# A change to a kernel

A Trainium2 kernel in raw Bass. Each change is traced through the code before it is run; then its result is given, and at the end why.

## The inputs

From the reference program:

~~~python
D_MODEL = 1024
BATCH = 1
SEQ = 1024
DEPTH = 1
N_META = 16
GLA_WIDTH = D_MODEL // 2
GLA_HEADS = 4
GLA_DV = GLA_WIDTH // GLA_HEADS
GLA_DK = GLA_DV // 2
GLA_QK = GLA_HEADS * GLA_DK
GATE_RANK = 16
GATE_NORM = 16.0
CHUNK = 64
SUB = 16
CONV_CH = D_MODEL - GLA_WIDTH
CONV_K = 3
D_FF = 4 * D_MODEL
EPS = 1e-6
PROJ_SIZES = (GLA_QK, GLA_QK, GLA_WIDTH, GLA_WIDTH, GATE_RANK, CONV_CH, CONV_CH, CONV_CH)
PROJ_WIDTH = 2 * GLA_QK + 2 * GLA_WIDTH + GATE_RANK + 3 * CONV_CH
_first_inputs = first_inputs
_narrow_inputs = first_inputs
HEAD_DIM = 64
W_FOX = (D_MODEL * 3 // 8) // HEAD_DIM * HEAD_DIM
N_HEADS_FOX = W_FOX // HEAD_DIM
CONV_CH_2 = D_MODEL // 4
W_DIL = D_MODEL - W_FOX - CONV_CH_2
N_HEADS_DIL = W_DIL // HEAD_DIM
DILATION_PAIRS = ((128, 1), (512, 4), (2048, 16))
CONV_K_2 = 31
FFN_CONV_K = 3
D_FF_2 = ((8 * D_MODEL // 3 + 127) // 128) * 128
Q_BLOCK = 128
OFF_QA = 0
OFF_KA = OFF_QA + W_FOX
OFF_VA = OFF_KA + W_FOX
OFF_FA = OFF_VA + W_FOX
def setup_inputs(seed=0):
    out = dict(first_inputs(seed))
    for name, value in second_inputs(seed + 1).items():
        if name != "x":
            out[name + "_2"] = value
    for name, value in third_inputs(seed + 2).items():
        if name != "x":
            out[name + "_3"] = value
    return out
def setup_inputs(seed=0):
    import zlib
    import numpy as np
    out = dict(_drawn_inputs(seed))
    spreads = {}
    factors = {'norm1_pre_3': 3.638, 'norm1_post_3': 3.91, 'b_pool_3': 3.636}
    for name, (base, spread) in spreads.items():
        noise = np.random.default_rng([zlib.crc32(name.encode()), seed]).standard_normal(out[name].shape)
        drawn = base * np.exp(spread * noise) if base else spread * noise
        out[name] = jnp.asarray(drawn.astype(out[name].dtype))
    for name, factor in factors.items():
        out[name] = (out[name] * factor).astype(out[name].dtype)
    return out
~~~

## The kernel

This version passes the check below. Parts that the changes do not touch are left out, as marked.

~~~python
from contextlib import ExitStack
import numpy as np
import concourse.bass as bass
from concourse import mybir
F = mybir.dt.float32
R = mybir.dt.float32r
BF = mybir.dt.bfloat16
U8 = mybir.dt.uint8
ALU = mybir.AluOpType
ACT = mybir.ActivationFunctionType
AX = mybir.AxisListType
MUL, ADD, SUB, MAX, MIN = ALU.mult, ALU.add, ALU.subtract, ALU.max, ALU.min
P = 128
S = 1024
NMETA = 16
# ... lines 16 to 22 stand in the diff
assert len(EARLY) + len(ROW_AT) == 44
LEVELS = (64, 32, 16, 8, 4, 2, 1)
# ... lines 25 to 28 left out
    at = 0
# ... lines 30 to 39 left out
    def __init__(self, sem, step=1):
        self.sem, self.step, self.n, self.at = sem, step, 0, {}
    def inc(self, *names):
        self.n += self.step
        for name in names:
            assert self.at.get(name, self.n) == self.n, name
            self.at[name] = self.n
        return self.sem, self.step
    def __call__(self, name):
        return self.sem, self.at[name]
    def now(self):
        return self.sem, self.n
# ... lines 52 to 54 left out
    def wait_ge(self, sem, value):
        if value > self.passed.get(sem.name, 0):
            self.passed[sem.name] = value
            self.e.wait_ge(sem, value)
# ... lines 59 to 69 left out
def half(hf):
    return slice(512 * hf, 512 * hf + 512)
def blk(c):
    return slice(P * c, P * c + P)
def stream(d):
    wl = [("gr", d["w_gr"], True)]
    def plan(name, ap, split=True):
        wl.append((name, ap, split))
    def mlp(up, dn, name_up, name_dn, sizes, pairs=False, aux=(), aux_at=()):
# ... lines 79 to 103 left out
    for m in range(4):
        plan(f"cc{m}", d["w_in"][16 + m])
        plan(f"cx{m}", d["w_in"][20 + m])
# ... lines 107 to 113 stand in the diff
    plan("fa", d["w_fa"])
    for n, m in (("vb", 15), ("qb", 9), ("kb", 12), ("va", 6), ("qa", 0), ("ka", 3)):
# ... lines 116 to 122 left out
    mlp("w_up2", "w_down2", "fup", "fdn", [2] + [4] * 5, pairs=True,
        aux=[(f"b{f}", d["w_in3"][f] if f < 12 else d["w_fc1"][f - 12]) for f in range(4, 44)], aux_at=ROW_AT)
# ... lines 125 to 147 left out
def sub(ap, li):
    w, lo = (2 * LEVELS[li], LEVELS[li]) if li < 7 else (2, li - 7)
# ... lines 150 to 182 left out
def build(nc, d, out):
    ctx = ExitStack()
    with ctx:
# ... lines 186 to 188 left out
        XO, HO = base, base + 32768
        GO = HO + 65536
        WO = GO + 65536
        RO = WO + 24576
        TO = RO + 4096
        CO = TO + 12288
        def at(name, off, shape, dt=F):
            return nc.alloc_sbuf_tensor_at(name, list(shape), dt, offset=off)
# ... lines 197 to 203 left out
        def unit(name, region, n, shape, dt=F):
            return at(name, region + 4096 * n, shape, dt)
        X = at("X", XO, [P, 8, S])
        HH, HL = at("HH", HO, [P, 8, S], R), at("HL", HO + 32768, [P, 8, S], R)
        GH, GL = at("GH", GO, [P, 8, S], R), at("GL", GO + 32768, [P, 8, S], R)
# ... lines 209 to 211 left out
        RT = at("RT", RO, [P, S])
        T = [at(f"T{i}", TO + 4096 * i, [P, S]) for i in range(3)]
        ps = [ctx.enter_context(nc.psum_tensor(f"ps{i}", [P, 1024], F)) for i in range(3)]
        misc = ctx.enter_context(nc.psum_tensor("ps3", [P, 1024], F))
# ... lines 216 to 220 left out
        gprod = const("gprod", [P, 16])
# ... lines 222 to 239 left out
        def col(name, i=0, n=1):
            a, m = COLS[name]
            return cols[:, a + i:a + i + n]
# ... lines 243 to 272 left out
        FM, SRD = at("FM", HO + 15 * 4096 + 3456, [P, 2, 4, 2]), at("SRD", HO + 15 * 4096 + 3520, [P, 8])
        SRF = at("SRF", HO + 15 * 4096 + 3552, [P, 8])
# ... lines 275 to 300 left out
        so = GO + 12 * 4096
# ... lines 302 to 304 left out
        BST = at("BST", so + 10752, [P, 8, 6])
        MV = at("MV", so + 10752 + 192, [P, 8, 2])
# ... lines 307 to 312 stand in the diff
        vsc = nc.dram_tensor("vsc", (S, 384), F, kind="Internal").ap()
        msc = nc.dram_tensor("msc", (S, 36), F, kind="Internal").ap()
# ... lines 315 to 321 stand in the diff
        WX = at("WX", GO + 4 * 4096, [P, 1024], R)
        def whi_of(name):
# ... lines 324 to 329 left out
        def wlo_of(name):
            n = int(np.prod(wl[widx[name]][1].shape[1:]))
            return wlo[widx[name] % 4][:, 0:n]
# ... lines 333 to 338 stand in the diff
        def mlp_plan(up, dn, sizes):
            todo = [("up", 0, j) for j in range(sizes[0])]
            for g in range(len(sizes)):
                if g + 1 < len(sizes):
                    todo += [("up", g + 1, j) for j in range(sizes[g + 1])]
                todo += [("dn", g, m) for m in range(8)]
            return todo
        slot = {}
        names = ("pe_done", "act_done", "dve_done", "pool_done")
# ... lines 348 to 354 stand in the diff
        ZB = [(T[1], T[2], None)] + [(T[0], T[1], T[2])] * 3
# ... lines 356 to 384 left out
        def either(name):
            return po(name) if name in po.at else dv(name)
# ... lines 387 to 405 left out
        def tensor(e):
# ... lines 407 to 411 left out
            one, two = rms[:, 8:16], rms[:, 32:40]
            lent = []
            def lend(g):
                lent.append(turn[0] % 3)
                slot[g] = lent[0]
            def returned(g):
                held[lent.pop()] = g
            def take(g):
                if turn[0] % 3 in lent:
                    turn[0] += 1
                n = turn[0] % 3
                turn[0] += 1
                if held[n]:
                    q.wait_ge(*freed(held[n]))
                held[n], slot[g] = g, n
                return ps[n]
            def weights(name, nk, m=P):
                return (whi_of(name).rearrange("p (k m) -> p k m", k=nk), wlo_of(name).rearrange("p (k m) -> p k m", k=nk))
            def begin(name, hi, lo, toks, nk, k0=0, m=P, ks=None, between=None):
# ... lines 431 to 436 left out
                def step(n):
# ... lines 438 to 448 left out
                    first, last = k == ks[0], k == ks[-1]
# ... lines 450 to 459 left out
            def job(name, hi, lo, toks, nk, **more):
                step = begin(name, hi, lo, toks, nk, **more)
                for n in range(nk):
                    step(n)
            def halves(names, hi, lo, toks, nk, k0=0, between=None, along=False):
                parts = []
                for hf in range(2):
                    order = [(n, k) for k in range(nk) for n in range(len(names))] if along else [(n, k) for n in range(len(names)) for k in range(nk)]
                    for n, k in order:
                        if n == len(parts):
                            parts.append((take(names[n]),) + weights(names[n], nk))
                            q.wait_ge(*po("lo " + names[n]))
# ... lines 472 to 474 left out
                        for tok in toks(k0 + k, hf):
                            q.wait_ge(*tok)
                        e.matmul(o_[:, half(hf)], whi_[:, k, :], hi[k0 + k][:, half(hf)], start=k == 0, stop=False)
                        e.matmul(o_[:, half(hf)], whi_[:, k, :], lo[k0 + k][:, half(hf)], start=False, stop=False)
# ... lines 479 to 484 stand in the diff
                for b in range(4):
                    i = e.matmul(misc[:, at_ + b:at_ + b + 1], T[2][:, blk(4 * hf + b)], ones[:, 0:1], start=(b == 0), stop=True, skip_group_check=True)
                i.then_inc(*pe.inc(f"{n} ss{hf}"))
            def spread_half(n, hf, o_, *tok):
# ... lines 489 to 492 left out
                i.then_inc(*pe.inc(f"{n} sp{hf}"))
# ... lines 494 to 524 left out
            def sums(n, last, lastb=None):
                q.wait_ge(*last)
                for b in range(8):
                    i = e.matmul(misc[:, 512 + b:513 + b], T[2][:, blk(b)], ones[:, 0:1], start=(b == 0), stop=True, skip_group_check=True)
                i.then_inc(*pe.inc(n + " ss"))
                if lastb:
                    q.wait_ge(*lastb)
                    for b in range(8):
                        i = e.matmul(misc[:, 520 + b:521 + b], T[1][:, blk(b)], ones[:, 0:1], start=False, stop=True, skip_group_check=True)
                    i.then_inc(*pe.inc(n + " ssb"))
# ... lines 535 to 540 left out
            def spread_misc(g, r, *tok):
                for t in tok:
                    q.wait_ge(*t)
                for b in range(8):
                    i = e.transpose(misc[:, blk(b)], r[:, b:b + 1].broadcast_to([P, P]), ident[:])
                i.then_inc(*pe.inc(g))
# ... lines 547 to 553 left out
            hhs, hls = [HH[:, k, :] for k in range(8)], [HL[:, k, :] for k in range(8)]
# ... lines 555 to 658 left out
            rows = []
            def row(f):
                e.matmul(misc[:, f:f + 1], adat[:, f % 2, :], ones[:, 0:1], start=True, stop=True).then_inc(*pe.inc(f"row{f}"))
            def row_step(n):
                for f in rows:
                    if f == 0:
                        q.wait_ge(*ac("n2 rt"))
# ... lines 666 to 673 stand in the diff
                        spread_misc(norm + " sp", one, dv(norm + " r1"))
                n = 0
                for what, g, j in mlp_plan(up, dn, sizes):
# ... lines 677 to 684 left out
                    elif norm or g < len(sizes) - 1 or j < 6:
# ... lines 686 to 690 left out
                        else:
                            halves([f"{dn}{g}_5", f"{dn}{g}_6", f"{dn}{g}_7"], ghs, gls, lambda k, hf: [po(f"{up}lo{4 * g + k - s_}")], sizes[g], k0=s_, between=tail)
# ... lines 693 to 699 stand in the diff
            job("gg0", hhs, hls, h3, 8)
            q.wait_ge(*dv("mod"))
# ... lines 702 to 1016 left out
            for n_, (t_, tok) in enumerate(((T[2], dv("nf acc5 h1")), (T[1], ac("nf sq6 h1")), (T[0], ac("nf sq7 h1")))):
                q.wait_ge(*tok)
# ... lines 1019 to 1022 left out
        def scalar(e):
# ... lines 1024 to 1027 left out
            def highs(upto):
                while todo and widx[todo[0]] <= upto:
                    name = todo.pop(0)
                    q.wait_ge(*dma[f"w{widx[name] % 4}"](name))
                    if name == "fa1_1":
# ... lines 1033 to 1038 stand in the diff
                        q.wait_ge(*pe(ring[ridx[name] - 2]))
                    e.activation(whi_of(name), raw_of(name), ACT.Copy).then_inc(*ac.inc("hi " + name))
            def behind(name):
                highs(widx[name] + 2)
            def square(n, k, x, *tok):
                for t in tok:
                    q.wait_ge(*t)
                if k == 0:
                    e.activation(T[2][:], x, ACT.Square).then_inc(*ac.inc(f"{n} sq0"))
                else:
                    if k > 2:
                        q.wait_ge(*either(f"{n} acc{k - 2}"))
                    e.activation(T[(k - 1) % 2][:], x, ACT.Square).then_inc(*ac.inc(f"{n} sq{k}"))
# ... lines 1052 to 1055 left out
            def root(n, width, double=False):
                q.wait_ge(*pe(n + (" ssb" if double else " ss")))
                e.activation(rms[:, 0:8], misc[:, 512:520], ACT.Sqrt, scale=1.0 / width, bias=epsc[:]).then_inc(*ac.inc(n + " sd"))
                if double:
                    q.wait_ge(*dv(n + " s2"))
                    e.activation(rms[:, 16:24], rms[:, 16:24], ACT.Sqrt, scale=1.0 / width, bias=epsc[:]).then_inc(*ac.inc(n + " sd2"))
            def to_rt(n, *tok):
                for t in tok:
                    q.wait_ge(*t)
                q.wait_ge(*pe(n + " sp"))
                e.activation(RT[:], misc[:], ACT.Copy).then_inc(*ac.inc(n + " rt"))
# ... lines 1067 to 1073 left out
            def meta_out(name, dst, *tok):
# ... lines 1075 to 1077 left out
                e.activation(dst, misc[0:dst.shape[0], 512:512 + dst.shape[1]], ACT.Copy).then_inc(*ac.inc(name + " meta"))
            def logsig(n, zs, bias, o_abs, *tok):
# ... lines 1080 to 1083 left out
                e.activation(o_abs, o_abs, ACT.Exp, scale=-1.0).then_inc(*ac.inc(n + " exp"))
                q.wait_ge(*ac.now())
                e.activation(o_abs, o_abs, ACT.Ln, bias=onec[0:o_abs.shape[0], :]).then_inc(*ac.inc(n + " ln"))
            def turned(g, dst):
                q.wait_ge(*pe(g))
                return e.activation(dst, v3(ps[slot[g]][:], 8), ACT.Copy)
            def high(n, x, dst, *tok, scale=1.0):
# ... lines 1091 to 1096 stand in the diff
            q.wait_ge(*dma["meta"]("meta"))
            highs(1)
            for n in range(2):
                e.activation(SQM[:, :, n, :], XM[:], ACT.Square).then_inc(*ac.inc("sqm" if n else "sqm0"))
            q.wait_ge(*pe("meta ss"))
            e.activation(st[0:2 * NMETA, 0:1], misc[0:2 * NMETA, 0:1], ACT.Sqrt, scale=1.0 / 1024, bias=epsc[0:2 * NMETA, :]).then_inc(*ac.inc("meta sd"))
# ... lines 1103 to 1132 left out
            def fills(name, only=None):
                for x in FILL.get(name, ()):
# ... lines 1135 to 1149 left out
                    elif x[0] == "front":
                        o_ = ps[slot[f"o{a}"]]
                        s4 = st[:, 4 * (a % 2):4 * (a % 2) + 4]
# ... lines 1153 to 1180 left out
            for m in range(4):
# ... lines 1182 to 1192 left out
                e.activation(T[(8 + m) % 3][:], U[:, 2:], ACT.Copy, scale=col("conv1", 3 * m + 2)).then_inc(*ac.inc(f"c1 {m}"))
# ... lines 1194 to 1198 left out
            high("yh7", T[(8 + 3) % 3][:], Yhi[7], dv("yc3"), pe("o7"))
            e.activation(SC[:], col("c", 0, 8), ACT.Silu).then_inc(*ac.inc("sc"))
# ... lines 1201 to 1210 stand in the diff
                    q.wait_ge(*dv(f"{up}t{f}"))
                    if bias:
# ... lines 1213 to 1215 left out
                    if f >= 8:
                        q.wait_ge(*pe(f"{dn}{f // 4 - 2}_7"))
# ... lines 1218 to 1220 left out
                    e.activation(GH[:, sl, :], t[:], ACT.Copy).then_inc(*ac.inc(f"{up}hi{f}"))
                for what, g, j in mlp_plan(up, dn, sizes):
# ... lines 1223 to 1239 left out
                    else:
# ... lines 1241 to 1243 left out
                        if g == 0 and first_copy:
                            q.wait_ge(*pe(f"{dn}0_{j}"))
                            for t_ in first_copy[1](j):
                                q.wait_ge(*t_)
                            e.activation(X[:, j, :], ps[slot[f"{dn}0_{j}"]][:], ACT.Copy).then_inc(*ac.inc(f"{first_copy[0]} {j}", f"free {dn}0_{j}"))
# ... lines 1249 to 1252 left out
            def after_row(name):
                i = widx[name] + 1
# ... lines 1255 to 1265 stand in the diff
            behind("gv0")
            def gate(m):
# ... lines 1268 to 1271 left out
                e.activation(YC[:, m, :], UC[:, m, 30:], ACT.Identity, scale=col("conv2", 31 * m + 30), bias=col("conv2_b", m)).then_inc(*ac.inc(f"yc{m}"))
# ... lines 1273 to 1584 left out
        def vector(e):
            q = Waits(e)
            def tt(o, a, b, op, *names):
                e.tensor_tensor(o, a, b, op).then_inc(*dv.inc(*names))
            def stt(o, a, s_, b, op0, op1, *names):
                e.scalar_tensor_tensor(out=o, in0=a, scalar=s_, in1=b, op0=op0, op1=op1).then_inc(*dv.inc(*names))
# ... lines 1591 to 1595 left out
            def low(n, x, g, hi, dst):
                q.wait_ge(*ac(n.replace("hl", "hh")))
                e.scalar_tensor_tensor(out=dst, in0=x, scalar=g, in1=hi.bitcast(F), op0=MUL, op1=SUB).then_inc(*dv.inc(n))
            def square_sum(n, k):
                if k == 0:
                    return
                q.wait_ge(*ac(f"{n} sq{k}"))
                if k > 1:
                    q.wait_ge(*either(f"{n} acc{k - 1}"))
                e.tensor_tensor(T[2][:], T[2][:], T[(k - 1) % 2][:], ADD).then_inc(*dv.inc(f"{n} acc{k}"))
# ... lines 1606 to 1705 left out
            def fills(name, only=None):
                for x in FILL.get(name, ()):
# ... lines 1708 to 1738 left out
                    elif x[0] == "front":
                        s4 = st[:, 4 * (a % 2):4 * (a % 2) + 4]
# ... lines 1741 to 1792 left out
            def to_x(name, m, *names):
                q.wait_ge(*pe(name))
                tt(X[:, m, :], ps[slot[name]][:], X[:, m, :], ADD, "free " + name, *names)
# ... lines 1796 to 1817 stand in the diff
                    t = T[f % 3]
                    q.wait_ge(*pe(f"{up}{f}"))
                    if f > 2:
                        q.wait_ge(*po(f"{up}lo{f - 3}"))
# ... lines 1822 to 1829 left out
                for what, g, j in mlp_plan(up, dn, sizes):
# ... lines 1831 to 1833 left out
                    if what == "up":
# ... lines 1835 to 1841 left out
                        elif f == 2 and not norm:
                            q.wait_ge(*ac("nx rt"))
# ... lines 1844 to 1855 left out
                            on_last(j - 1)
                if norm:
# ... lines 1858 to 1867 stand in the diff
            q.wait_ge(*dv.now())
# ... lines 1869 to 1871 left out
            q.wait_ge(*ac("n3 rt"))
# ... lines 1873 to 2297 left out
        def gpsimd(e):
# ... lines 2299 to 2302 left out
            def lows(upto):
                while todo and widx[todo[0]] <= upto:
                    name = todo.pop(0)
                    q.wait_ge(*ac("hi " + name))
                    e.tensor_tensor(wlo_of(name), raw_of(name), whi_of(name).bitcast(F), SUB).then_inc(*po.inc("lo " + name))
            def behind(name):
                lows(widx[name] + 2)
            def tt(o, a, b, op, *names):
                e.tensor_tensor(o, a, b, op).then_inc(*po.inc(*names))
            def square_sum(n, k):
                q.wait_ge(*ac(f"{n} sq{k}"))
                if k > 1:
                    q.wait_ge(*either(f"{n} acc{k - 1}"))
                tt(T[2][:], T[2][:], T[(k - 1) % 2][:], ADD, f"{n} acc{k}")
            def low(n, x, hi, dst, tok):
                q.wait_ge(*tok)
                tt(dst, x, hi.bitcast(F), SUB, n)
# ... lines 2320 to 2339 left out
            for m in range(4):
                for n in ("cc", "cx", "cb"):
                    behind(f"{n}{m}")
                    for x in FILL.get(f"{n}{m}", ()):
                        if x[0] == "back":
                            c = x[1]
                            low(f"yl c{c}a", SGC[:, c % 2, 0:2], GH[:, 0:2, blk(c)], GH[:, 4:6, blk(c)], ac(f"yh c{c}"))
# ... lines 2347 to 2354 stand in the diff
                for t in tok:
                    q.wait_ge(*t)
                tt(w_, w_, vec.unsqueeze(2).broadcast_to([P, 8, P]), MUL, name)
            def mlp(up, dn, sizes, step=None, late=1):
                n = 0
                for what, g, j in mlp_plan(up, dn, sizes):
# ... lines 2361 to 2365 left out
                    if what == "up" and 4 * g + j >= late:
# ... lines 2367 to 2378 stand in the diff
                q.wait_ge(*dma[f"x{k}"]("spill1"))
# ... lines 2380 to 2485 left out
        def sync(e):
            q = Waits(e)
            w_todo = list(range(len(wl)))
            def load(sem_name, o, i, name):
                e.dma_start(o, i).then_inc(*dma[sem_name].inc(name))
            def loads(upto):
                while w_todo and w_todo[0] <= upto:
                    j = w_todo.pop(0)
                    name, ap, sp_ = wl[j]
                    if j >= 4:
                        n0, _, sp0 = wl[j - 4]
# ... lines 2497 to 2501 left out
            def behind(name):
                loads(widx[name] + 4)
# ... lines 2504 to 2558 left out
            q.wait_ge(*dv("c1 3"))
            for k in (6, 7):
# ... lines 2561 to 2577 stand in the diff
            q.wait_ge(*ac("vbT2"))
            load("vs", vsc.rearrange("(b p) c -> p b c", p=P), VB[:], "vs")
# ... lines 2580 to 2652 left out
        (pe, ac, dv, po), dma = counts(Draft)
# ... lines 2654 to 2656 left out
        (pe, ac, dv, po), dma = counts(Count)
# ... lines 2658 to 2696 left out
    a["w_ada"] = tiles(g["w_ada_3"])
# ... lines 2698 to 2782 left out
~~~

## The check

Each version is built for the chip and then run in the instruction-level simulator with its race detector on. The run must end, and the outputs must be finite and agree with the reference within bounds. A version can fail by a data race, a semaphore race, a deadlock, NaN or inf, wrong values, a read of memory that it has not written, or a refusal by the build. The simulator fills memory that was never written with NaN and refuses most reads of bytes that still belong to an earlier tile. The race detector takes semaphore waits and drains, with what follows from them, as order. Queue order serves between TensorE's matmuls and transposes, except in the row-tile case below; on another engine it does not order a compute instruction's write after an earlier compute instruction's read, whatever the distance. It also counts as data races, when nothing orders them, two engines on one PSUM bank and 32-partition quadrant, reads included; two matmuls from different row tiles of one tiling mode into one bank and quadrant; and two Pool instructions in which different Q7 cores both read or both write the same 16 partitions, the cores being counted from each operand's start partition. A wait on an engine's compute instruction covers its earlier compute instructions. Most reads of SBUF or PSUM bytes last written under another tensor's name are refused, padding included.

## Change 1, to the kernel above

~~~diff
--- before.py
+++ after.py
@@ -16,7 +16,8 @@
 EPS = 1e-6
 FF2 = 2816
 NPAIR = FF2 // 128
-ADA_AT = sorted([n for n in range(4, 88) if (n - 4) % 12 in (0, 1, 2, 5, 7, 9)] + [15, 27, 39, 51, 63, 75])
+ADAS = [[3 * (n // 2) + i for i in ((0, 1) if n % 2 == 0 else (2,))] for n in range(32)]
+PARTS = ("p1", "p5", "p6", "p2", "p7", "p4", "p3")
 EARLY = ("qa1", "qa2", "ka0", "ka1")
 ROW_AT = [n for n in range(2, 62) if n < 5 or 14 <= n < 53 and (n - 14) % 12 < 3
           or n >= 18 and (n - 18) % 12 in range(1, 7) or n == 61]
@@ -107,7 +108,13 @@
         plan(f"cb{m}", d["w_in"][12 + m])
     for m in range(8):
         plan(f"wo{m}", d["w_out"][m])
-    mlp("w_up", "w_down", "up", "dn", [4] * 8, aux=[(f"ada{m}", d["w_ada"][m]) for m in range(48)], aux_at=ADA_AT)
+    for m in range(32):
+        plan(f"up{m}", d["w_up"][m])
+    for n in range(32):
+        g, m = divmod(n, 8)
+        plan(f"dn{g}_{m}", d["w_down"][m, :, 1024 * g:1024 * g + 1024])
+        for f in ADAS[n]:
+            plan(f"ada{f}", d["w_ada"][f], split=False)
     w = d["w_in2"]
     for n, m in (("gg0", 20), ("gv0", 18), ("gg1", 21), ("gv1", 19)):
         plan(n, w[m])
@@ -307,6 +314,16 @@
         RV = at("RV", so + 10752 + 256, [P, 8])
         PBI = at("PBI", so + 10752 + 288, [P, 4])
         XR = unit("XR", HO, 0, [P, 8, S])
+        OAT = {"p1": HO + 32768, "p5": HO + 49152, "p6": HO, "p4": HO + 16384, "p2": GO, "p7": GO + 16384, "p3": GO + 32768}
+        OH = {p: at(f"OH{p}", OAT[p], [P, 4, 512], R) for p in PARTS}
+        OL = {p: at(f"OL{p}", OAT[p] + 8192, [P, 4, 512], R) for p in PARTS}
+        OF = {p: at(f"OF{p}", OAT[p] + 8192, [P, 4, 512]) for p in PARTS}
+        so = GO + 12 * 4096
+        SF = {p: [at(f"SF{p}{i}", so + 2048 * (2 * j + i), [P, 512]) for i in range(2)] for j, p in enumerate(("p5", "p6", "p3"))}
+        SL = {p: [at(f"SL{p}{i}", so + 2048 * (2 * j + i), [P, 512], R) for i in range(2)] for j, p in enumerate(("p5", "p6", "p3"))}
+        TX, RL = unit("TX", GO, 15, [P, S]), at("RL", RO, [P, S], R)
+        HF, GF = unit("HF", HO, 8, [P, 8, S]), unit("GF", GO, 8, [P, 8, S])
+        hsc = nc.dram_tensor("hsc", (32, P, S), F, kind="Internal").ap()
         ysc = nc.dram_tensor("ysc", (P, 8, S), F, kind="Internal").ap()
         sgsc = nc.dram_tensor("sgsc", (P, 4, S), F, kind="Internal").ap()
         xsc = nc.dram_tensor("xsc", (P, 8, S), F, kind="Internal").ap()
@@ -315,7 +332,7 @@
         csc = nc.dram_tensor("csc", (6, S), F, kind="Internal").ap()
         wl = stream(d)
         widx = {name: i for i, (name, ap, sp_) in enumerate(wl)}
-        cut = [name for name, ap, sp_ in wl if sp_]
+        cut = [name for name, ap, sp_ in wl if sp_ and not (name[:2] == "up")]
         cidx = {name: i for i, name in enumerate(cut)}
         ring = [name for name in cut if name != "fa1_1"]
         ridx = {name: i for i, name in enumerate(ring)}
@@ -333,6 +350,25 @@
         def raw_of(name):
             n = int(np.prod(wl[widx[name]][1].shape[1:]))
             return raw[widx[name] % 4][:, 0:n]
+        wb = ridx["wo6"] % 2
+        WH = [at(f"WH{i}", WO + 16384 + 4096 * ((wb + i // 2) % 2) + 2048 * (i % 2), [P, 512], R) for i in range(4)]
+        def pair_of(t, n):
+            return (f"{t}{2 * n}", f"{t}{2 * n + 1}")
+        def part(t, n, p):
+            a, b = pair_of(t, n)
+            if (t, n) == ("up", 0) and p in ("p5", "p6"):
+                h = half(p == "p6")
+                return RT[:, h], RL[:, h]
+            if p in SF:
+                return SF[p][n % 2][:], SL[p][n % 2][:]
+            name, h = {"p1": (a, 0), "p2": (a, 1), "p7": (b, 0), "p4": (b, 1)}[p]
+            return raw_of(name)[:, half(h)], wlo_of(name)[:, half(h)]
+        def corners(t, n):
+            xz, yw = ps[slot[t + " xz"]], ps[slot[t + " yw"]]
+            return xz[:, half(0)], xz[:, half(1)], yw[:, half(0)], yw[:, half(1)]
+        TB = [TX, T[1], T[0], T[2]]
+        def hidden(n):
+            return TB[2 * (n % 2)], TB[2 * (n % 2) + 1]
         metas = ["gr", "k0", "k1"] + [f"v{m}" for m in range(4)] + [f"{n}{m}" for m in range(4) for n in ("cc", "cx")]
         def mt_of(name):
             return MT[name not in ("gr", "k0", "k1")][:, 0:16 if name == "gr" else P]
@@ -348,7 +384,7 @@
         dnames = (["const", "meta", "mask", "wg", "sgl0", "sgl1", "vs", "cs", "cn0", "cn1", "cn2", "v4", "v16", "b3", "out"]
                   + [f"x{k}" for k in range(8)] + [f"w{k}" for k in range(4)] + [f"sg{k}" for k in range(4)]
                   + [f"yc{k}" for k in range(4)] + [f"yl{k}" for k in range(4)] + ["ml", "mn"]
-                  + [f"xr{k}" for k in range(8)])
+                  + [f"xr{k}" for k in range(8)] + [f"h{k}" for k in range(4)] + [f"hr{k}" for k in range(16)])
         sems = {n: sem(n) for n in names} | {n: sem("d_" + n) for n in dnames}
         def counts(kind):
             return [kind(sems[n]) for n in names], {n: kind(sems[n], 16) for n in dnames}
@@ -479,6 +515,32 @@
                         i = e.matmul(o_[:, half(hf)], wlo_[:, k, :], hi[k0 + k][:, half(hf)], start=False, stop=k == nk - 1)
                         if k == nk - 1:
                             i.then_inc(*pe.inc(names[n] if hf else names[n] + " h0"))
+            def fast(t, n, ready=None, between=None):
+                bx, bz, by, bw = corners(t, n)
+                bank = {"p1": bx, "p2": bx, "p5": bz, "p3": bz, "p6": by, "p7": by, "p4": bw}
+                for j, p in enumerate(PARTS):
+                    w = 7 * n + j
+                    q.wait_ge(*po(f"{t}lo {n} {p}"))
+                    if p == "p2":
+                        q.wait_ge(*ac(f"{t}s {n}"))
+                    elif p == "p7":
+                        q.wait_ge(*dv(f"{t}u2 {n}"))
+                    elif p == "p3":
+                        q.wait_ge(*dv(f"{t}c22a {n}"))
+                    elif n:
+                        q.wait_ge(*dv({"p1": f"{t}c11 {n - 1}", "p5": f"{t}c12a {n - 1}", "p6": f"{t}u3 {n - 1}", "p4": f"{t}c21a {n - 1}"}[p]))
+                    wh, wl_ = WH[w % 4][:].rearrange("p (k m) -> p k m", k=4), part(t, n, p)[1].rearrange("p (k m) -> p k m", k=4)
+                    for k in range(4):
+                        if between:
+                            between(p, k)
+                        if ready:
+                            for tok in ready(p, k):
+                                q.wait_ge(*tok)
+                        e.matmul(bank[p], wh[:, k, :], OH[p][:, k, :], start=k == 0 and p not in ("p2", "p7", "p3"), stop=False, skip_group_check=True)
+                        e.matmul(bank[p], wh[:, k, :], OL[p][:, k, :], start=False, stop=False, skip_group_check=True)
+                        i = e.matmul(bank[p], wl_[:, k, :], OH[p][:, k, :], start=False, stop=k == 3, skip_group_check=True)
+                    freed_ = {"p2": pair_of(t, n)[:1], "p4": pair_of(t, n)[1:]}.get(p, ())
+                    i.then_inc(*pe.inc(f"{t}{n} {p}", *freed_))
             def sums_half(n, hf, at_, *tok):
                 for t in tok:
                     q.wait_ge(*t)
@@ -666,8 +728,8 @@
                     q.wait_ge(*dv(f"red ada{f}"))
                     row(f)
                 rows.clear()
-                if n in ADA_AT:
-                    rows.append(ADA_AT.index(n))
+                if n >= 0:
+                    rows.extend(ADAS[n])
             def mlp(up, dn, sizes, htok, norm=None, nlast=None, step=None):
                 def norm_in(k):
                     if k == 5:
@@ -693,7 +755,23 @@
                         if step:
                             step(n)
                     n += 1
-            mlp("up", "dn", [4] * 8, lambda k: [dv(f"hl2 {k}")], "n2", dv("n2 acc7"), step=row_step)
+            take("up xz")
+            take("up yw")
+            def ready2(p, k):
+                return [po(f"o1l {k}")] if p == "p1" else [dv(f"o2l {k}")] if p == "p2" else [po(f"o{p[1]}l {k}")]
+            def norm2(p, k):
+                if (p, k) == ("p6", 2):
+                    sums("n2", dv("n2 acc7"))
+                elif (p, k) == ("p7", 2):
+                    spread_misc("n2 sp", one, dv("n2 r1"))
+            for n in range(16):
+                fast("up", n, ready=None if n else ready2, between=None if n else norm2)
+            for n in range(32):
+                g, j = divmod(n, 8)
+                if (g, j) == (3, 0):
+                    lend("n3 sq")
+                job(f"dn{g}_{j}", ghs if g % 2 else hhs, gls if g % 2 else hls, lambda k: [either(f"dnl {8 * g + k}")], 8)
+                row_step(n)
             row_step(-1)
             def h3(k):
                 return [dv(f"hl3 {k}")]
@@ -1033,6 +1111,8 @@
                         q.wait_ge(*pe("wo30"))
                     elif name == "fa2_7_7":
                         q.wait_ge(*pe("fa1_31"))
+                    elif name in ("dn0_0", "dn0_1"):
+                        q.wait_ge(*pe("up15 p7" if name == "dn0_0" else "up15 p3"))
                     elif name in ("fdn0_6", "fupa6"):
                         q.wait_ge(*pe("fdn0_3" if name == "fdn0_6" else "fdn0_4"))
                     elif ridx[name] >= 2:
@@ -1091,6 +1171,35 @@
                 for t in tok:
                     q.wait_ge(*t)
                 e.activation(dst, x, ACT.Copy, scale=scale).then_inc(*ac.inc(n))
+            def fast_hi(t, w, *tok):
+                n, p = w // 7, PARTS[w % 7]
+                a, b = pair_of(t, n)
+                if p in ("p1", "p2"):
+                    q.wait_ge(*dma[f"w{widx[a] % 4}"](a))
+                elif p == "p4":
+                    q.wait_ge(*dma[f"w{widx[b] % 4}"](b))
+                else:
+                    q.wait_ge(*dv(f"{t}s{p[1]} {n}"))
+                for x in tok:
+                    q.wait_ge(*x)
+                if w > 3:
+                    q.wait_ge(*pe(f"{t}{(w - 4) // 7} {PARTS[(w - 4) % 7]}"))
+                e.activation(WH[w % 4][:], part(t, n, p)[0], ACT.Copy).then_inc(*ac.inc(f"{t}hi {n} {p}"))
+            def operands2(k):
+                q.wait_ge(*dv(f"x2 {k}"))
+                if k == 0:
+                    q.wait_ge(*dv("yl7"))
+                    q.wait_ge(*pe("cb3"))
+                g = col("norm_mlp", k)
+                if k < 4:
+                    high(f"o1f {k}", X[:, k, half(0)], OF["p1"][:, k, :], scale=g)
+                    high(f"o1h {k}", X[:, k, half(0)], OH["p1"][:, k, :], scale=g)
+                square("n2", k, X[:, k, :])
+                if k < 4:
+                    high(f"o5h {k}", OF["p5"][:, k, :], OH["p5"][:, k, :], dv(f"o5f {k}"))
+                else:
+                    high(f"o6h {k - 4}", OF["p6"][:, k - 4, :], OH["p6"][:, k - 4, :], dv(f"o6f {k - 4}"))
+                    high(f"o4h {k - 4}", OF["p4"][:, k - 4, :], OH["p4"][:, k - 4, :], dv(f"o4f {k - 4}"))
             highs(0)
             q.wait_ge(*dv("tm"))
             e.activation(HM[:, :, 0, :], TM[:], ACT.Copy).then_inc(*ac.inc("hmh"))
@@ -1201,10 +1310,62 @@
             for m in range(8):
                 behind(f"wo{m}")
                 if m:
-                    high(f"hh2 {m - 1}", X[:, m - 1, :], HH[:, m - 1, :], dv(f"x2 {m - 1}"), dv("yl7"), pe("cb3"), scale=col("norm_mlp", m - 1))
-                    square("n2", m - 1, X[:, m - 1, :])
-            high("hh2 7", X[:, 7, :], HH[:, 7, :], dv("x2 7"), scale=col("norm_mlp", 7))
-            square("n2", 7, X[:, 7, :])
+                    operands2(m - 1)
+                if m == 7:
+                    fast_hi("up", 0, pe("wo6"))
+                    fast_hi("up", 1, pe("wo6"))
+            operands2(7)
+            for i in range(4):
+                high(f"o2h {i}", X[:, i + 4, half(0)], OH["p2"][:, i, :], pe("wo7"), scale=col("norm_mlp", i + 4))
+            fast_hi("up", 2, pe("wo7"))
+            for i in range(4):
+                high(f"o3f {i}", X[:, i + 4, half(1)], OF["p3"][:, i, :], scale=col("norm_mlp", i + 4))
+            fast_hi("up", 3, pe("wo7"))
+            def spilled(t, n, hf):
+                return dma[f"h{2 * (n % 2) + hf}"](f"{t}h {2 * n + hf}")
+            def fast_s(t, n):
+                q.wait_ge(*pe(f"{t}{n} p1"))
+                if n > 1:
+                    q.wait_ge(*spilled(t, n - 2, 1))
+                elif n == 0:
+                    q.wait_ge(*dv("n2 acc6"))
+                else:
+                    q.wait_ge(*pe("n2 ss"))
+                e.activation(hidden(n)[1][:, half(1)], corners(t, n)[0], ACT.Copy).then_inc(*ac.inc(f"{t}s {n}"))
+            def fast_square(t, n, hf):
+                x = hidden(n)[hf]
+                q.wait_ge(*dv(f"{t}c21 {n}" if hf else f"{t}c12 {n}"))
+                q.wait_ge(*dv(f"{t}c22 {n}"))
+                e.activation(x[:], x[:], ACT.Square).then_inc(*ac.inc(f"{t}sq {2 * n + hf}"))
+            for n in range(16):
+                for j in range(7):
+                    if 7 * n + j + 3 > 3 and 7 * n + j + 3 < 112:
+                        fast_hi("up", 7 * n + j + 3)
+                    if n and j == 0:
+                        fast_square("up", n - 1, 1)
+                    elif j == 1:
+                        fast_s("up", n)
+                        if n:
+                            fast_square("up", n - 1, 0)
+                    if (n, j) == (0, 2):
+                        root("n2", 1024)
+                    elif (n, j) == (0, 3):
+                        for i in range(4):
+                            high(f"o7h {i}", OF["p7"][:, i, :], OH["p7"][:, i, :], dv(f"o7f {i}"))
+                        for i in range(4):
+                            high(f"o3h {i}", X[:, i + 4, half(1)], OH["p3"][:, i, :], scale=col("norm_mlp", i + 4))
+                    elif (n, j) == (0, 4):
+                        to_rt("n2")
+                    if (n, j) == (15, 4):
+                        for k in range(4):
+                            high(f"dnh {k}", HF[:, k, :], HH[:, k, :], dma[f"hr{k}"](f"hr {k}"), pe("up15 p6"))
+                    elif (n, j) == (15, 5):
+                        highs(widx["dn0_0"])
+                    elif (n, j) == (15, 6):
+                        for k in range(4, 8):
+                            high(f"dnh {k}", HF[:, k, :], HH[:, k, :], dma[f"hr{k}"](f"hr {k}"), pe("up15 p4"))
+            fast_square("up", 15, 1)
+            fast_square("up", 15, 0)
             def mlp(up, dn, sizes, norm, pre, bias=None, first_copy=None, after=None, on_last=None, rt_free=()):
                 def drain(f):
                     t = T[f % 3]
@@ -1255,11 +1416,20 @@
                 if i < len(wl) and not wl[i][2]:
                     highs(i + 2)
             def on_last3(m):
-                high(f"hh3 {m}", X[:, m, :], HH[:, m, :], dv(f"dn x7 {m}"), *([pe("up31")] if m == 0 else []), scale=gprod[:, m:m + 1])
+                high(f"hh3 {m}", X[:, m, :], HH[:, m, :], dv(f"dn x3 {m}"), *([pe("dn2_7")] if m == 0 else []), scale=gprod[:, m:m + 1])
                 if m == 0:
-                    q.wait_ge(*po("uplo31"))
+                    q.wait_ge(*dma["h3"]("uph 31"))
                 square_off("n3", m, X[:, m, :])
-            mlp("up", "dn", [4] * 8, "n2", [pe("wo7")], after=after_row, on_last=on_last3)
+            for n in range(32):
+                g, j = divmod(n, 8)
+                highs(widx[f"dn{(n + 1) // 8}_{(n + 1) % 8}"] if n < 31 else widx["gg0"])
+                if g < 3:
+                    f = 8 * g + 8 + j
+                    k = 8 * (1 - g % 2) + j
+                    high(f"dnh {f}", (HF if g % 2 else GF)[:, j, :], (HH if g % 2 else GH)[:, j, :], dma[f"hr{k}"](f"hr {f}"))
+                elif j:
+                    on_last3(j - 1)
+            on_last3(7)
             behind("gg0")
             root("n3", 1024, double=True)
             to_rt("n3")
@@ -1796,22 +1966,108 @@
             def weigh(n, m, g):
                 q.wait_ge(*dv.now())
                 low(f"{n} {m}", X[:, m, :], g, HH[:, m, :], HL[:, m, :])
+            def fast_sums(t, n):
+                a, b = pair_of(t, n)
+                q.wait_ge(*dma[f"w{widx[a] % 4}"](a))
+                q.wait_ge(*dma[f"w{widx[b] % 4}"](b))
+                if n > 1:
+                    q.wait_ge(*pe(f"{t}{n - 2} p3"))
+                a1, a2, b1, b2 = raw_of(a)[:, half(0)], raw_of(a)[:, half(1)], raw_of(b)[:, half(0)], raw_of(b)[:, half(1)]
+                s1, s2 = part(t, n, "p5")[0], part(t, n, "p6")[0]
+                tt(s1, b1, b2, ADD, f"{t}s5 {n}")
+                tt(b1, b1, a1, SUB, f"{t}s7 {n}")
+                q.wait_ge(*dv(f"{t}s5 {n}"))
+                tt(s2, s1, a1, SUB, f"{t}s6 {n}")
+                if n:
+                    fast_sum4(t, n)
+            def fast_sum4(t, n):
+                q.wait_ge(*dv(f"{t}s6 {n}"))
+                tt(part(t, n, "p3")[0], raw_of(pair_of(t, n)[0])[:, half(1)], part(t, n, "p6")[0], SUB, f"{t}s3 {n}")
+            def finish(o, x, hf, relu, *names):
+                if relu:
+                    stt(o, x, 0.0, RT[:, half(hf)], MAX, MUL, *names)
+                else:
+                    tt(o, x, RT[:, half(hf)], MUL, *names)
+            def fast_step(t, n, p, relu, last=False):
+                bx, bz, by, bw = corners(t, n)
+                ha, hb = hidden(n)
+                q.wait_ge(*pe(f"{t}{n} {p}"))
+                if p == "p6":
+                    q.wait_ge(*ac(f"{t}s {n}"))
+                    if n > 1:
+                        q.wait_ge(*dma[f"h{2 * (n % 2)}"](f"{t}h {2 * n - 4}"))
+                    tt(ha[:, half(1)], hb[:, half(1)], by, ADD, f"{t}u2 {n}")
+                elif p == "p2":
+                    finish(ha[:, half(0)], bx, 0, relu, f"{t}c11 {n}")
+                elif p == "p7":
+                    tt(hb[:, half(0)], hb[:, half(1)], by, ADD, f"{t}u3 {n}")
+                    q.wait_ge(*dv.now())
+                    tt(hb[:, half(1)], hb[:, half(0)], bz, ADD, f"{t}c22a {n}")
+                    q.wait_ge(*dv.now())
+                    finish(hb[:, half(1)], hb[:, half(1)], 1, relu, f"{t}c22 {n}")
+                elif p == "p4":
+                    tt(hb[:, half(0)], hb[:, half(0)], bw, ADD, f"{t}c21a {n}", *([f"free {t} yw"] if last else []))
+                    q.wait_ge(*dv.now())
+                    finish(hb[:, half(0)], hb[:, half(0)], 0, relu, f"{t}c21 {n}")
+                elif p == "p3":
+                    tt(ha[:, half(1)], ha[:, half(1)], bz, ADD, f"{t}c12a {n}", *([f"free {t} xz"] if last else []))
+                    q.wait_ge(*dv.now())
+                    finish(ha[:, half(1)], ha[:, half(1)], 1, relu, f"{t}c12 {n}")
+            def operand5(k):
+                q.wait_ge(*ac(f"o1f {k}"))
+                stt(OF["p5"][:, k, :], X[:, k, half(1)], col("norm_mlp", k), OF["p1"][:, k, :], MUL, SUB, f"o5f {k}")
             for m in range(8):
                 q.wait_ge(*dma[f"x{m}"]("load2"))
+                if m == 7:
+                    square_sum("n2", 6)
+                    fast_sums("up", 0)
                 to_x(f"wo{m}", m, f"x2 {m}")
-                if m:
-                    weigh("hl2", m - 1, col("norm_mlp", m - 1))
+                if 0 < m < 5:
+                    operand5(m - 1)
+                if m > 3:
+                    g = col("norm_mlp", m)
+                    q.wait_ge(*dv.now())
+                    stt(OF["p6"][:, m - 4, :], X[:, m, half(1)], g, OF["p5"][:, m - 4, :], MUL, SUB, f"o6f {m - 4}")
+                    q.wait_ge(*dv.now())
+                    stt(OF["p4"][:, m - 4, :], X[:, m, half(0)], g, OF["p6"][:, m - 4, :], MUL, SUB, f"o4f {m - 4}")
+                if 0 < m < 7:
                     square_sum("n2", m - 1)
-            weigh("hl2", 7, col("norm_mlp", 7))
+            q.wait_ge(*pe("wo7"))
+            fast_sum4("up", 0)
             square_sum("n2", 7)
+            for i in range(4):
+                q.wait_ge(*ac(f"o2h {i}"))
+                stt(OL["p2"][:, i, :], X[:, i + 4, half(0)], col("norm_mlp", i + 4), OH["p2"][:, i, :].bitcast(F), MUL, SUB, f"o2l {i}")
+            for i in range(4):
+                q.wait_ge(*ac(f"o3f {i}"))
+                stt(OF["p7"][:, i, :], X[:, i, half(1)], col("norm_mlp", i), OF["p3"][:, i, :], MUL, SUB, f"o7f {i}")
+            for n in range(16):
+                if n == 0:
+                    factors("n2")
+                elif n < 15:
+                    fast_sums("up", n + 1)
+                fast_step("up", n, "p6", True)
+                if n == 0:
+                    fast_sums("up", 1)
+                    q.wait_ge(*ac("n2 rt"))
+                fast_step("up", n, "p2", True)
+                fast_step("up", n, "p7", True)
+                if n == 15:
+                    for k in range(4, 8):
+                        if k == 6:
+                            fast_step("up", n, "p4", True, last=True)
+                        q.wait_ge(*ac(f"dnh {k}"))
+                        tt(HL[:, k, :], HF[:, k, :], HH[:, k, :].bitcast(F), SUB, f"dnl {k}")
+                else:
+                    fast_step("up", n, "p4", True)
+                fast_step("up", n, "p3", True, last=n == 15)
             def row_sum(name, f, *tok):
                 q.wait_ge(*po(name))
                 for t in tok:
                     q.wait_ge(*t)
                 e.tensor_reduce(adat[:, f % 2, :], raw_of(name).rearrange("p (k m) -> p m k", k=8), AX.X, ADD).then_inc(*dv.inc("red " + name))
             def row_step(n):
-                if n in ADA_AT:
-                    f = ADA_AT.index(n)
+                for f in ADAS[n]:
                     row_sum(f"ada{f}", f, *([pe(f"row{f - 2}")] if f > 1 else []))
             def mlp(up, dn, sizes, norm, x_name, on_last, bias=False, step=None, first=None):
                 def drain(f):
@@ -1858,10 +2114,19 @@
                     on_last(7)
             def on_last3(m):
                 if m == 0:
-                    q.wait_ge(*pe("up31"))
+                    q.wait_ge(*dma["h1"]("uph 29"))
+                    q.wait_ge(*dma["h2"]("uph 30"))
                 weigh("hl3", m, gprod[:, m:m + 1])
                 square_sums("n3", m, gsq[:, m:m + 1])
-            mlp("up", "dn", [4] * 8, "n2", "dn x", on_last3, step=row_step)
+            for n in range(32):
+                g, j = divmod(n, 8)
+                if g:
+                    q.wait_ge(*dv(f"dn x{g - 1} {j}"))
+                to_x(f"dn{g}_{j}", j, f"dn x{g} {j}")
+                row_step(n)
+                if g == 3 and j:
+                    on_last3(j - 1)
+            on_last3(7)
             q.wait_ge(*pe("row47"))
             tt(mod[:], misc[:, 0:48], col("b_ada", 0, 48), ADD, "mod")
             factors("n3", double=True)
@@ -2347,8 +2612,45 @@
                             low(f"yl c{c}", SGC[:, c % 2, 2:4], GH[:, 2:4, blk(c)], GL[:, 2:4, blk(c)], ac(f"yh c{c}"))
                     for k in {"cc3": (4, 5), "cx3": (6,)}.get(f"{n}{m}", ()):
                         low(f"yl{k}", YR[:, k - 4, :], Yhi[k], Ylo[k], ac(f"yh{k}"))
+            def fast_lo(t, w):
+                n, p = w // 7, PARTS[w % 7]
+                x, o = part(t, n, p)
+                q.wait_ge(*ac(f"{t}hi {n} {p}"))
+                if p in ("p1", "p4", "p5"):
+                    q.wait_ge(*dv(f"{t}s6 {n}"))
+                elif p in ("p2", "p6"):
+                    q.wait_ge(*dv(f"{t}s3 {n}"))
+                e.tensor_tensor(o, x, WH[w % 4][:].bitcast(F), SUB).then_inc(*po.inc(f"{t}lo {n} {p}"))
+            def operand_low(p, i, *tok):
+                for t in tok:
+                    q.wait_ge(*t)
+                low(f"o{p[1]}l {i}", OF[p][:, i, :], OH[p][:, i, :], OL[p][:, i, :], ac(f"o{p[1]}h {i}"))
             for m in range(8):
                 behind(f"wo{m}")
+                if 0 < m < 5:
+                    operand_low("p1", m - 1, dv(f"o5f {m - 1}"))
+                if m > 4:
+                    operand_low("p5", m - 5, dv(f"o6f {m - 5}"))
+                    operand_low("p6", m - 5, dv(f"o4f {m - 5}"))
+                    operand_low("p4", m - 5)
+            fast_lo("up", 0)
+            fast_lo("up", 1)
+            operand_low("p5", 3, dv("o6f 3"))
+            operand_low("p6", 3, dv("o4f 3"))
+            operand_low("p4", 3)
+            fast_lo("up", 2)
+            fast_lo("up", 3)
+            for i in range(4):
+                operand_low("p7", i)
+            fast_lo("up", 4)
+            fast_lo("up", 5)
+            for i in range(4):
+                operand_low("p3", i, dv(f"o7f {i}"))
+            for w in range(6, 112):
+                fast_lo("up", w)
+            for k in range(4):
+                low(f"dnl {k}", HF[:, k, :], HH[:, k, :], HL[:, k, :], ac(f"dnh {k}"))
+            lows(widx["dn0_0"])
             def row_tile(name, vec, *tok):
                 w_ = raw_of(name).rearrange("p (k m) -> p k m", k=8)
                 q.wait_ge(*dma[f"w{widx[name] % 4}"](name))
@@ -2367,12 +2669,13 @@
                         for f in (range(late + 1) if 4 * g + j == late else [4 * g + j]):
                             sl = 4 * (f // 4 % 2) + f % 4
                             low(f"{up}lo{f}", T[f % 3][:], GH[:, sl, :], GL[:, sl, :], ac(f"{up}hi{f}"))
-            def row_step(n, name):
-                if n in ADA_AT:
-                    f = ADA_AT.index(n)
+            for n in range(32):
+                g, j = divmod(n, 8)
+                lows(widx[f"dn{(n + 1) // 8}_{(n + 1) % 8}"] if n < 31 else widx["gg0"])
+                if g < 3:
+                    low(f"dnl {8 * g + 8 + j}", (HF if g % 2 else GF)[:, j, :], (HH if g % 2 else GH)[:, j, :], (HL if g % 2 else GL)[:, j, :], ac(f"dnh {8 * g + 8 + j}"))
+                for f in ADAS[n]:
                     row_tile(f"ada{f}", SC[:], ac("sc"))
-                    lows(widx[name] + 3)
-            mlp("up", "dn", [4] * 8, row_step)
             behind("gg0")
             behind("gv0")
             for k in range(8):
@@ -2561,17 +2864,33 @@
                 load(f"x{k}", X[:, k, :], d["xT"][:, k, :], "load2")
             for m in range(8):
                 behind(f"wo{m}")
-            n = 0
-            for what, g, j in mlp_plan("up", "dn", [4] * 8):
-                name = f"up{4 * g + j}" if what == "up" else f"dn{g}_{j}"
-                behind(name)
-                if n in ADA_AT:
-                    behind(f"ada{ADA_AT.index(n)}")
-                n += 1
-                if what == "dn" and g == 7 and j:
-                    q.wait_ge(*dv(f"dn x7 {j - 1}"))
+            def spill(t, n, hf):
+                q.wait_ge(*ac(f"{t}sq {2 * n + hf}"))
+                load(f"h{2 * (n % 2) + hf}", hsc[2 * n + hf], hidden(n)[hf][:], f"{t}h {2 * n + hf}")
+            def reload(t, f, k, *tok):
+                for x in tok:
+                    q.wait_ge(*x)
+                q.wait_ge(*dma[f"h{f % 4}"](f"{t}h {f}"))
+                load(f"hr{k}", (HF if k < 8 else GF)[:, k % 8, :], hsc[f], f"hr {f}")
+            for n in range(16):
+                if n == 15:
+                    for k in range(8):
+                        reload("up", k, k, pe("up15 p1" if k < 4 else "up15 p5"))
+                loads(widx["up0"] + 2 * n + 4)
+                loads(widx["up0"] + 2 * n + 5)
+                spill("up", n, 1)
+                spill("up", n, 0)
+            for n in range(32):
+                g, j = divmod(n, 8)
+                if g < 3:
+                    reload("up", 8 * g + 8 + j, 8 * (1 - g % 2) + j, pe("up15 p3"), dma["h0"]("uph 28"), *([pe(f"dn{g - 1}_7")] if g else []))
+                elif j:
+                    q.wait_ge(*dv(f"dn x3 {j - 1}"))
                     load(f"x{j - 1}", xsc[:, j - 1, :], X[:, j - 1, :], "spill1")
-            q.wait_ge(*dv("dn x7 7"))
+                behind(f"dn{g}_{j}")
+                for f in ADAS[n]:
+                    behind(f"ada{f}")
+            q.wait_ge(*dv("dn x3 7"))
             load("x7", xsc[:, 7, :], X[:, 7, :], "spill1")
             for name in ("gg0", "gv0", "gg1", "gv1", "fa", "vb0", "vb1", "vb2"):
                 behind(name)
~~~

### Trace

1. Hunks in order.
- Constants: `ADA_AT` goes; `ADAS` (32 lists) and `PARTS` (7 names) arrive.
- `stream`: 32 `up`, then 32 `dn` tiles with K=1024 each, with `ada` between them.
- Tensors: `OH/OL/OF` over H and G, `SF/SL` at GO+49152, `TX` at GO+61440, `RL` over RT, DRAM `hsc`.
- `cut` drops `up*`. `WH` is four 2048-byte slots over whi. Helpers `part`, `corners`, `hidden`.
- Semaphores `h0..3` and `hr0..15`.
- PE: `fast`, row lists, main loop. ACT: ring waits, `fast_hi`, `operands2`, `fast_s`, squares, `dnh`.
- DVE: `fast_sums`, `fast_sum4`, `fast_step`, operands, `dnl 4..7`, down loop.
- Pool: `fast_lo`, `operand_low`, down loop. Sync: `spill`, `reload`.

2. Algebra. With tiles a and b, halves a1,a2 (k<4, k>=4) and b1,b2: s5=b1+b2, s6=s5-a1, `raw b1`=b1-a1, s3=a2-s6. Operands: p1=B11, p5=B12-B11, p6=B22-p5, p4=B21-p6, p7=B12-B22, p3=B22, p2=B21. This is Winograd's form with the signs of p7's two factors both flipped and p4's flipped once. Outputs: c11=P1+P2, u2=P1+P6, u3=u2+P7, c22=u3+P5, c21=u3+P4, c12=u2+P5+P3. With p4's sign flipped, `ADD` is right. `ADAS[0]=[0,1]`, `ADAS[1]=[2]`, `ADAS[31]=[47]`: 48 rows. The values close.

3. PSUM. Each ps tensor is two banks: bx and bz in xz, by and bw in yw. p1 starts bx; ACT copies it (`{t}s`); p2 waits `ac(s n)` and accumulates. p6 starts by; DVE reads it for u2; p7 waits `u2`. p5 starts bz; c22a reads it; p3 waits `c22a`. Later starts wait `c11`, `c12a`, `u3`, `c21a` of n-1. Only p1, p5, p6 and p4 start a group, one per bank, so per the Trainium skill's PSUM page the accumulation bits survive until the second product. No bank is shared by two engines unordered here.

4. Space and aliases. p2, p7 and p3 end at GO+49152; six SF slots of 2048 end at GO+61440, where TX begins. The H parts fill 65536 exactly. OF is overwritten in place by OL, and PE reads OL under that name. The ACT/Pool handoff for p1 at k=0 waits `o5f 0`, so OF p1 is not overwritten before DVE reads it. For p5 the wait is `o6f`, for p6 `o4f`, for p3 `o7f`. These close.

5. WH slots. w=0,1 lie in the slot of wo6 and wait `pe("wo6")`; w=2,3 lie in that of wo7 and wait `pe("wo7")`. Last trip: w=108..111 is p2,p7,p4,p3 of n=15, slots 0..3. `dn0_0` takes slots 0,1 and waits `up15 p7`; `dn0_1` takes 2,3 and waits `up15 p3`. Closed.

6. RT as scratch for n=0. s1 and s2 sit in RT; p5 and p6 low parts go to RL. Does `to_rt("n2")` overwrite them early? It waits `pe("n2 sp")`, which PE issues in p7 at k=2, after p5 and p6 and after `po("uplo 0 p7")`. The DVE read of s2 in s3 precedes `n2 r1`, on which the spread waits. Closed.

7. Raw weight tiles, now with DVE as a writer. In `fast_sums("up", 0)`:
`tt(s1, b1, b2, ADD, f"{t}s5 {n}")`
`tt(b1, b1, a1, SUB, f"{t}s7 {n}")`
`q.wait_ge(*dv(f"{t}s5 {n}"))`
`tt(s2, s1, a1, SUB, f"{t}s6 {n}")`
The first instruction reads `raw_of("up1")` columns 0..511. The second writes exactly those columns. Is there a wait between them? `tt` only issues `e.tensor_tensor(...).then_inc(...)`; it holds no wait. The wait on s5 comes one instruction later, before s6, where it orders the read of s1 but not the write of b1.

8. Could an earlier wait cover it? s5 is a fresh increment made by the instruction just before s7, so no wait issued before can have reached its value. The two dma waits concern the loads. The check's rule says queue order on an engine other than TensorE does not order a write after an earlier read, whatever the distance. So the read of b1 by s5 and the write of b1 by s7 are unordered. The pair recurs for n=1 (`up3`) through `fast_sums("up", 1)`, and for every n from 2 to 15 (`up5` to `up31`) through `fast_sums("up", n + 1)`. The Trainium skill's VectorE page describes a flush between operations that spaces starts but warns it is not a data fence; it gives no order that the detector would accept.

9. Comparison inside the same hunk: in `fast_step` p7, u3 reads `hb[:, half(1)]`, then `q.wait_ge(*dv.now())` stands before c22a writes those bytes. There the write after read is covered; in `fast_sums` it is not.

10. Remaining raw-tile traffic. ACT's hi of p7 waits `s7`. A reload of a's slot waits, in lines left out, on something about that tile; the new `freed_` names put `up0` on p2 and `up1` on p4. p2's lo waits `s3` (the last DVE read of a2) and p4's lo waits `s6`. SF p3[0] is first written after `pe("wo7")`. For n>1, reuse of SF slots waits `{t}{n-2} p3`, the last product of that pair. These close as far as printed.

11. Hidden tiles. n even uses TX,T1 and n odd T0,T2. u2 at n=2 waits the spill of h0 (`uph 0`); `fast_s` at n=2 waits `uph 1`. c11 is written after that u2 wait. `fast_s` at n=0 waits `n2 acc6` for T1 and at n=1 `n2 ss` for T2. The squares wait c12 or c21, and c22, and the spills wait the squares. `hr` semaphores are reused only after `pe(dn{g-1}_7)`, which follows the ACT and Pool reads. No second fault is found.

12. Progress. `fast_sums("up",0)` waits up0 and up1, whose slots are those of wo4 and wo5. ACT reaches `fast_hi 0` after `operands2(6)`, whose tokens DVE gives at m<=6. No cycle shows. Semaphores grow by 20 to 73 in the listed names, below the 256 on the core, of which some are reserved.

13. Weighing. The algebra, bank order, slots and spills hold. One fault is met on every schedule: DVE's s5 reads the first half of the b tile and s7 overwrites it with no wait between. The numbers could well come out right, but the race detector should report it at the first pair, before the normed MLP finishes. The forecast is a data race in SBUF.

Verdict before the run: it fails with a data race (chance of passing: 7 in 100).

### Result

The version passed the check. It also gave the right result on a Trainium2 chip.

## Why change 1 passed

A near version failed with a data race:

~~~text
RaceCondition: Single-core race (core 0)
WRITE(SFp50_185) without proper synchronization with prior op READ(GL_53) which is PE instruction #2313, but this WRITE is only synchronized with PE instructions through #2287.
Prior Instruction I-11498 :  PE Matmult out=[dt.float32@ps2_set:[[1024, 128], [1, 512]]] in=[dt.float32r@GL_53_set+4096:[[8192, 128], [1, 512]], dt.float32r@whi0_62_set+512:[[1024, 128], [1, 128]]] start_tensor_calc=False stop_tensor_calc=False tile_size=(128, 128) tile_position=(0, 0) 
[cut]
~~~

From that version to this one (the hunks that bear on the fault; 2 others are left out):

~~~diff
--- before.py
+++ after.py
@@ -322,5 +322,5 @@
         SF = {p: [at(f"SF{p}{i}", so + 2048 * (2 * j + i), [P, 512]) for i in range(2)] for j, p in enumerate(("p5", "p6", "p3"))}
         SL = {p: [at(f"SL{p}{i}", so + 2048 * (2 * j + i), [P, 512], R) for i in range(2)] for j, p in enumerate(("p5", "p6", "p3"))}
-        TX = unit("TX", GO, 15, [P, S])
+        TX, RL = unit("TX", GO, 15, [P, S]), at("RL", RO, [P, S], R)
         HF, GF = unit("HF", HO, 8, [P, 8, S]), unit("GF", GO, 8, [P, 8, S])
         hsc = nc.dram_tensor("hsc", (32, P, S), F, kind="Internal").ap()
@@ -357,4 +357,7 @@
         def part(t, n, p):
             a, b = pair_of(t, n)
+            if (t, n) == ("up", 0) and p in ("p5", "p6"):
+                h = half(p == "p6")
+                return RT[:, h], RL[:, h]
             if p in SF:
                 return SF[p][n % 2][:], SL[p][n % 2][:]
@@ -1971,11 +1974,14 @@
                     q.wait_ge(*pe(f"{t}{n - 2} p3"))
                 a1, a2, b1, b2 = raw_of(a)[:, half(0)], raw_of(a)[:, half(1)], raw_of(b)[:, half(0)], raw_of(b)[:, half(1)]
-                s1, s2, s4 = (SF[p][n % 2][:] for p in ("p5", "p6", "p3"))
+                s1, s2 = part(t, n, "p5")[0], part(t, n, "p6")[0]
                 tt(s1, b1, b2, ADD, f"{t}s5 {n}")
                 tt(b1, b1, a1, SUB, f"{t}s7 {n}")
                 q.wait_ge(*dv(f"{t}s5 {n}"))
                 tt(s2, s1, a1, SUB, f"{t}s6 {n}")
-                q.wait_ge(*dv.now())
-                tt(s4, a2, s2, SUB, f"{t}s3 {n}")
+                if n:
+                    fast_sum4(t, n)
+            def fast_sum4(t, n):
+                q.wait_ge(*dv(f"{t}s6 {n}"))
+                tt(part(t, n, "p3")[0], raw_of(pair_of(t, n)[0])[:, half(1)], part(t, n, "p6")[0], SUB, f"{t}s3 {n}")
             def finish(o, x, hf, relu, *names):
                 if relu:
@@ -2027,4 +2033,6 @@
                 if 0 < m < 7:
                     square_sum("n2", m - 1)
+            q.wait_ge(*pe("wo7"))
+            fast_sum4("up", 0)
             square_sum("n2", 7)
             for i in range(4):
~~~

The tightest place is the scratch for the first pair's weight sums. `SF["p5"][0]` starts at `so`, GO + 49152, which is slice k=4 of `GL` (GO + 32768 + 4·4096). The last `wo` products still read that slice as their low operand.

The near version wrote s1 to `SF[p][n % 2]` at m == 7, when DVE had waited only through `wo6`. Its message pairs `WRITE(SFp50_185)` with PE #2313 reading `GL_53` at element 4096, the same byte 16384, synchronized only through #2287. That matmul is likely part of `wo7`.

This version sends s1 and s2 of n=0 to `RT` through `part`, with low parts in `RL`. It delays s3, whose slot is GO + 57344 (`GL` slice 6), behind `q.wait_ge(*pe("wo7"))`. The n=1 slots are written only after `fast_step("up", 0, "p6", True)`, whose `pe` wait covers `wo7`. `to_rt("n2")` refills `RT` only after the spread in p7, past p5 and p6.

The rule, from the check and the message: a write needs a semaphore path from another engine's earlier read of the same bytes.

The pair blamed, s5 reading b1 and s7 writing it, was not reported. The stated queue-order rule would call it a race, and no printed line explains the silence. On the chip, the Trainium skill's strict FIFO and pipeline flush likely protect it.

The trace in hindsight. The forecast was wrong. Steps 7 and 8 took `tt(s1, b1, b2, ADD, f"{t}s5 {n}")` followed by `tt(b1, b1, a1, SUB, f"{t}s7 {n}")` as a certain report. They read the check's sentence correctly and found no wait, yet the run passed, so the certainty given in step 13 was unfounded. The printed code does not show why the detector stays silent.

Step 9 offered false support. The `q.wait_ge(*dv.now())` before c22a is needed because c22a reads `hb[:, half(0)]`, which u3 has just written. It says nothing about whether a write after a read needs a wait.

Step 4 summed the space of G but never named `SF` over `GL` slices 4 to 6 while `wo7` reads them. Steps 6 and 10 did close RT's reuse and the `pe("wo7")` wait on `SF p3[0]`, without saying which readers that wait guards. `so` and `GL`'s offset, both printed, show the overlap. No second fault was named.

To carry over. When scratch is laid over an operand region while the previous stage's last product is still running, turn the offsets into slices of the old tensor and check that each first write waits for the last product that reads those slices or goes elsewhere.
